# A change to a kernel

A Trainium2 kernel in raw Bass. Each change is traced through the code before it is run; then its result is given, and at the end why.

## The inputs

From the reference program:

~~~python
D_MODEL = 1024
BATCH = 1
SEQ = 512
DEPTH = 1
DEC_BATCH = 8
DEC_SEQ = 8
PAST_LEN = 4096
PAGE_SIZE = 128
N_META = 16
MLA_HEADS = 8
MLA_NOPE = 64
MLA_ROPE = 32
MLA_V = 64
MLA_KV_LORA = 256
MLA_Q_LORA = 768
MLA_SCALE = (MLA_NOPE + MLA_ROPE) ** -0.5
DSA_HEADS = 8
DSA_HEAD_DIM = 64
DSA_SCALE = DSA_HEAD_DIM ** -0.5
IDX_HEADS = 8
IDX_DIM = 64
TOPK_MAX = 256
D_FF = 2816
CONV_W = 3
ROPE_THETA = 10000.0
EPS = 1e-6
Q_BLOCK = 128
NEG_INF = -1e30
MIX_SIZES = (MLA_Q_LORA, MLA_KV_LORA, MLA_ROPE,
             DSA_HEADS * DSA_HEAD_DIM, DSA_HEADS * DSA_HEAD_DIM, DSA_HEADS * DSA_HEAD_DIM,
             IDX_HEADS * IDX_DIM, IDX_DIM, IDX_HEADS, D_MODEL, D_MODEL)
D_IN = (MLA_Q_LORA + MLA_KV_LORA + MLA_ROPE + 3 * DSA_HEADS * DSA_HEAD_DIM
        + IDX_HEADS * IDX_DIM + IDX_DIM + IDX_HEADS + 2 * D_MODEL)
kernel_name = 'mla_dsa_gated_hybrid_step'
~~~

The reference program's inputs, by name, type and shape:

~~~text
x_prompt: float32 [1, 512, 1024]
x_sample: float32 [8, 8, 1024]
cache_mla_ckv: float32 [1, 320, 128, 256]
cache_mla_kpe: float32 [1, 320, 128, 32]
cache_dsa_k: float32 [1, 320, 128, 8, 64]
cache_dsa_v: float32 [1, 320, 128, 8, 64]
cache_idx_k: float32 [1, 320, 128, 64]
state_ffn_conv: float32 [1, 8, 2, 2816]
page_table: int32 [8, 32]
meta_tokens: float32 [16, 1024]
norm1_g: float32 [1, 1024]
w_in: float32 [1, 1024, 5224]
g_q: float32 [1, 768]
g_kv: float32 [1, 256]
w_uq: float32 [1, 768, 8, 96]
w_uk: float32 [1, 256, 8, 64]
w_uv: float32 [1, 256, 8, 64]
w_br_a: float32 [1, 512, 1024]
w_br_b: float32 [1, 512, 1024]
w_o: float32 [1, 1024, 1024]
norm2_g: float32 [1, 1024]
w_ffn_g: float32 [1, 1024, 2816]
w_ffn_u: float32 [1, 1024, 2816]
ffn_conv_w: float32 [1, 3, 2816]
ffn_conv_b: float32 [1, 2816]
w_ffn_d: float32 [1, 2816, 1024]
final_g: float32 [1024]
~~~

## The kernel

This version passes the check below. Parts that the changes do not touch are left out, as marked.

~~~python
from contextlib import ExitStack
import numpy as np
import concourse.bass as bass
import concourse.mybir as mybir
F32 = mybir.dt.float32
I32 = mybir.dt.int32
U32 = mybir.dt.uint32
ACT = mybir.ActivationFunctionType
ALU = mybir.AluOpType
AX = mybir.AxisListType
D = 1024
KD = D // 128
NP = 528
NM = 16
NB = 8
NT = 8
NS = NB * NT
H = 8
# ... lines 19 to 21 left out
QL, KVL, PE_, HD = 768, 256, 32, 64
# ... lines 23 to 25 left out
NEG = -1e30
TAKEN = -3e38
DUMMY = 3e38
MLA_SCALE = 96.0 ** -0.5
DSA_SCALE = 64.0 ** -0.5
TOPK_P = 132
TOPK_S = 256
NTILE = 5
TW = [128, 128, 128, 128, 80]
NCOL = 592
LAST = 576
# ... lines 37 to 59 left out
        self.last = Last()
    def sem(self, signal):
        name = SHARED.get(signal, signal)
        if name not in self.sems:
            self.sems[name] = self.ctx.enter_context(self.nc.semaphore(name))
        return self.sems[name]
    def tick(self, signal, *key, by=1):
        name = SHARED.get(signal, signal)
        self.count[name] = self.count.get(name, 0) + by
        assert (signal, *key) not in self.now or not key, (signal, key)
        self.now[(signal, *key)] = self.count[name]
        self.last.sem, self.last.value = self.sem(signal), self.count[name]
        return by
    def upto(self, signal, *key):
        return 1 if self.values is None else self.values[(signal, *key)]
# ... lines 75 to 79 left out
class Region:
    def __init__(self, mem, start, end):
        self.mem, self.at, self.end = mem, start, end
    def take(self, *shape, dtype=F32):
        n = int(np.prod(shape))
        assert self.at + n <= self.end, ("SBUF", shape, self.at + n - self.end)
        v = self.mem[:, self.at:self.at + n]
        self.at += n
        if dtype is not F32:
            v = v.bitcast(dtype)
        if len(shape) == 2:
            v = v.rearrange("p (a b) -> p a b", a=shape[0])
        elif len(shape) == 3:
            v = v.rearrange("p (a b c) -> p a b c", a=shape[0], b=shape[1])
        elif len(shape) == 4:
            v = v.rearrange("p (a b c d) -> p a b c d", a=shape[0], b=shape[1], c=shape[2])
        return v
def token_cols(m):
    return slice(128 * m, 128 * m + TW[m])
def trunk(nc, I, O, scratch, events):
    ctx = ExitStack()
    with ctx:
        S = Signals(nc, ctx, events)
        sem, tick, upto, same, last = S.sem, S.tick, S.upto, S.same, S.last
        mem = ctx.enter_context(nc.sbuf_tensor("mem", [128, 53200], F32))
        PS = ctx.enter_context(nc.psum_tensor("PS", [128, 8, 512], F32))
        K = Region(mem, 0, 31000)
        ident = K.take(128)
# ... lines 108 to 115 left out
        w_i = K.take(5, 8)
        ptx = K.take(NB, dtype=I32)
        idx_row = K.take(NB, dtype=U32)
        idx_ckv = K.take(NB, 4, dtype=U32)[:, :, 0:2]
        small = K.take(64)
        wuv = K.take(2, 512)
        heads_at = K.at
        qT, kT, vm = K.take(H, NCOL), K.take(H, NP), K.take(5, 512)
        lent_end = K.at
        qiT, kiT = K.take(4, NCOL), K.take(NCOL)
        qb_at = K.at
        qbT, kbT, vb = K.take(4, NCOL), K.take(4, NCOL), K.take(5, 512)
        ql_s, qpe_s, qi_s = K.take(2, 512), K.take(512), K.take(512)
# ... lines 129 to 138 left out
        A = Region(mem, K.at, 53200)
# ... lines 140 to 151 left out
        slot_bias = T.take(TOPK_S)
        new_bias = T.take(8, 8)
        picks_at = A.at
# ... lines 155 to 182 stand in the diff
        dots_k = P.take(H, 128)
        sel_at = P.at
        p_sel = P.take(2, 64, 8)
# ... lines 186 to 192 left out
        wide_tri = mem[:, tables_at:tables_at + 640]
        S2 = Region(mem, picks_at, picks_at + ROW)
        s_sel, head_max, head_sum = S2.take(H, 128 + NS), S2.take(8), S2.take(8)
        C = Region(mem, K.at, rows_at)
# ... lines 197 to 201 left out
        kpe_raw = C2.take(1024)
# ... lines 203 to 206 left out
        fold = C.take(64)
# ... lines 208 to 210 left out
        o_rows = C3.take(KVL)
# ... lines 212 to 222 stand in the diff
        relu_i = mem[:, heads_at:heads_at + 2048].rearrange("p (a n) -> p a n", a=4)
        wb = mem[:, heads_at + 2048:heads_at + 2048 + NB * 72]
        wi_spread = mem[:, heads_at + 2688:heads_at + 2816]
# ... lines 226 to 265 left out
        units += [("gt", i) for i in range(len(gate_tiles))]
        gate_out = ckvT
        banks, before = {}, {}
# ... lines 269 to 310 left out
        turns = [(("h", m, j), None) for m in range(NTILE) for j in range(2)]
# ... lines 312 to 358 left out
                    sem(f"stored_{name}_p" + (str(m) if name == "kb" else "")),
# ... lines 360 to 362 left out
                    sem(f"stored_{name}_p" + (str(m) if name == "kb" else "")),
# ... lines 364 to 445 left out
            ins.then_inc(sem("turned_act"), tick("turned_act", *key))
# ... lines 447 to 469 left out
                        dve.wait_ge(sem("q_b_stored"), upto("q_b_stored", 0))
# ... lines 471 to 473 left out
                    sem("b_roped"), tick("b_roped", *u))
                if u == ("qi", 4):
                    dve.wait_ge(sem("b_roped"), upto("b_roped", *u))
# ... lines 477 to 526 left out
                pe.wait_ge(sem("b_roped"), upto("b_roped", *u))
# ... lines 528 to 567 left out
                pe.wait_ge(sem("turned_act"), upto("turned_act", "cq", m, 1))
# ... lines 569 to 574 left out
                pe.wait_ge(sem("turned_act"), upto("turned_act", "cq", 4, 2))
# ... lines 576 to 584 left out
                pe.wait_ge(sem("turned_act"), upto("turned_act", "wt", 0, 3))
                pe.wait_ge(sem("turned_act"), upto("turned_act", "uq", 4, 1))
# ... lines 587 to 630 left out
        def wait_stored(eng, name):
            if name == "kb":
                for m in range(NTILE):
                    eng.wait_ge(sem(f"stored_kb_p{m}"), upto(f"stored_kb_p{m}", m))
            else:
                eng.wait_ge(sem(f"stored_{name}_p"), upto(f"stored_{name}_p", 4))
# ... lines 637 to 642 left out
            eng.wait_ge(sem("b_roped"), upto("b_roped", "kb", 4))
            eng.wait_ge(sem("turned_act"), upto("turned_act", "kb", 4, 0))
# ... lines 645 to 658 left out
            ins.then_inc(sem("sturned"), tick("sturned", key))
        def act_sturn(act, key, dst, src):
            act.wait_ge(sem("sturned"), upto("sturned", key))
# ... lines 662 to 715 left out
            pe.wait_ge(sem("turned_act"), upto("turned_act", "sm", 3, 0))
# ... lines 717 to 719 left out
            pe.wait_ge(sem("turned_act"), upto("turned_act", "sm", 4, 0))
# ... lines 721 to 789 left out
        def gp_index_loads(gp, batches):
            ik_rows = I["cache_idx_k"].rearrange("l n (q r) d -> (l n q) (r d)", q=4)
            gp.wait_ge(sem("index_ready"), upto("index_ready"))
            for b in batches:
# ... lines 794 to 796 left out
                    gp.wait_ge(sem("ik_turned"), upto("ik_turned", (b - 5, 1), 1))
                gp.indirect_dma_start(ik_raw[b % 5], None, ik_rows,
                                      bass.IndirectOffsetOnAxis(ap=idx_row[:, b:b + 1], axis=0)).then_inc(
                    sem(f"ik_in{b % 5}"), tick(f"ik_in{b % 5}", b, by=16))
        def gp_latent_load(gp, n):
            kpe_rows = I["cache_mla_kpe"].rearrange("l n (q r) d -> (l n q) (r d)", q=4)
            ckv_rows = I["cache_mla_ckv"].rearrange("l n (q r) c -> (l n q) (r c)", q=8)
            b, j = n // 2, n % 2
            if j == 0:
                if b:
                    gp.wait_ge(sem("sturned"), upto("sturned", ("p", b - 1, 1)))
                gp.indirect_dma_start(kpe_raw, None, kpe_rows,
                                      bass.IndirectOffsetOnAxis(ap=idx_row[:, b:b + 1], axis=0)).then_inc(
                    sem("kpe_in"), tick("kpe_in", b, by=16))
            if n >= 4:
                gp.wait_ge(sem("latents_used"), upto("latents_used", 2 * (n - 4) + 1))
            gp.indirect_dma_start(slot_pairs[n % 4], None, ckv_rows,
                                  bass.IndirectOffsetOnAxis(ap=idx_ckv[:, b, j:j + 1], axis=0)).then_inc(
                sem(f"ckv_in{n % 4}"), tick(f"ckv_in{n % 4}", n, by=16))
        def sp_heads(sp):
            sp.wait_ge(sem("turned_act"), upto("turned_act", "uq", 4, 1))
            sp.dma_start(scratch["qi"], mem[:, lent_end:qb_at]).then_inc(sem("heads_stored"), tick("heads_stored", by=16))
            sp.dma_start(scratch["qT"], flat(qT)[0:96]).then_inc(sem("heads_stored"), tick("heads_stored", by=16))
            sp.wait_ge(sem("unit_act"), upto("unit_act", "kl", 0))
            sp.dma_start(scratch["kT"], flat(kT)[0:96]).then_inc(sem("heads_stored"), tick("heads_stored", by=16))
            sp.wait_ge(sem("unit_act"), upto("unit_act", "vm", 4))
            sp.dma_start(scratch["vm"][:, 0:2048], flat(vm)[:, 0:2048]).then_inc(
                sem("heads_stored"), tick("heads_stored", by=16))
            sp.dma_start(scratch["vm"][0:16, 2048:2560], flat(vm)[0:16, 2048:2560]).then_inc(
                sem("heads_stored"), tick("heads_stored", by=16))
        def sp_gates(sp):
            for b in range(NB):
                sp.dma_start(pages_q[8 * b:8 * b + 8, :], I["page_table"][b].partition_broadcast(8)).then_inc(
                    sem("tables_in"), tick("tables_in", by=16))
            for i, (j, ft) in enumerate(gate_tiles):
                sp.wait_ge(sem("unit_act"), upto("unit_act", "gt", i))
                sp.dma_start(scratch["gates"][:, j, ft, :], gate_out[:, i % 2, :]).then_inc(
# ... lines 834 to 848 stand in the diff
            sp.wait_ge(sem("q_b_stored"), upto("q_b_stored", 0))
# ... lines 850 to 853 left out
            sp.dma_start(flat(qT)[0:96], scratch["qT"]).then_inc(sem("heads_back"), tick("heads_back", by=16))
            sp.wait_ge(sem("latent_dots"), upto("latent_dots", NB - 1, 3))
            sp.dma_start(mem[:, lent_end:qb_at], scratch["qi"]).then_inc(sem("qi_back"), tick("qi_back", by=16))
            sp.dma_start(flat(kT)[0:96], scratch["kT"]).then_inc(sem("heads_back"), tick("heads_back", by=16))
            sp.dma_start(flat(vm)[:, 0:2048], scratch["vm"][:, 0:2048]).then_inc(
                sem("heads_back"), tick("heads_back", by=16))
            sp.dma_start(flat(vm)[0:16, 2048:2560], scratch["vm"][0:16, 2048:2560]).then_inc(
                sem("heads_back"), tick("heads_back", by=16))
            sp.wait_ge(sem("latents_used"), upto("latents_used", 4 * (NB - 1) + 3))
            sp.dma_start(vb[:, 0:4, :], O["new_v_p"][0, 0, 0:512].rearrange("(m p) h d -> p m (h d)", p=128)
# ... lines 864 to 869 stand in the diff
                slot = raw_slot(n).rearrange("p (j c) -> p j c", j=8)
# ... lines 871 to 874 left out
            def dots(b):
                pe.wait_ge(sem("kpe_in"), upto("kpe_in", b))
# ... lines 877 to 887 left out
                        wait_unit_read(pe, ("gt", len(gate_tiles) - 1))
# ... lines 889 to 970 left out
            for h in range(H):
                par = slice(64 * (h % 2), 64 * (h % 2) + 64)
# ... lines 973 to 984 left out
                                    start=f == 0, stop=f == 1)
# ... lines 986 to 991 stand in the diff
                row = row_scores[b % 2]
# ... lines 993 to 1079 left out
        def find_rows(dve, link, i):
# ... lines 1081 to 1117 left out
            else:
                link(dve.tensor_tensor(new_bias[q], same_b[q].unsqueeze(2).to_broadcast([NS, 8, 8]),
# ... lines 1120 to 1125 stand in the diff
            dve.tensor_tensor(fold, ident[:, 0:64], ident[:, 64:128], ALU.add).then_inc(
# ... lines 1127 to 1178 left out
        KEYS = [128, 256, 384, 512, NP]
        heads_of = lambda x: [x] if x[1] == 4 else [(x[0], x[1], 2 * x[2]), (x[0], x[1], 2 * x[2] + 1)]
        pair_of = lambda g: g if g[1] == 4 else (g[0], g[1], g[2] // 2)
        tile = lambda kind, m, n=range(4): [(kind, m, i) for i in n]
        quads = range(2)
        pairs_p = (tile("a", 4, quads) + tile("a", 0) + tile("b", 4, quads) + tile("a", 1) + tile("b", 0, range(2)) +
                   tile("a", 2) + tile("b", 0, range(2, 4)) + tile("a", 3) + tile("b", 1) + tile("b", 2) + tile("b", 3))
# ... lines 1186 to 1192 stand in the diff
        parts = [(ft, c) for ft in range(KD) for c in range(2)]
        parts_at = {late + 4 + n: parts[2 * n:2 * n + 2] for n in range(8)}
        part_cols = [slice(0, UP_A), slice(UP_A, NCOL)]
# ... lines 1196 to 1210 stand in the diff
            if n >= 2:
                pe_order.append(("weigh", pairs_p[n - 2]))
            for i in index_at.get(n, []):
                pe_order.append(("score", i))
            if n in parts_at:
# ... lines 1216 to 1226 stand in the diff
                singles += 1
            bank_before[g] = [e for e in (next((e for e in groups_p[:n][::-1] if b in banks_p[e]), None)
                                          for b in banks_p[g]) if e]
# ... lines 1230 to 1232 left out
        def q_cols(m):
            return slice(128 * m, 128 * m + 128) if m < 4 else slice(LAST, LAST + 16)
        def scores_at(g):
# ... lines 1236 to 1242 stand in the diff
            eng.wait_ge(sem("o_s_out"), upto("o_s_out", 0))
            eng.wait_ge(sem("picks_done"), upto("picks_done"))
        def pe_prompt(pe):
            phase_c_done(pe)
            def score(x):
# ... lines 1248 to 1255 left out
                for g in heads_of(x):
                    h = g[2]
                    par = slice(64 * (h % 2), 64 * (h % 2) + 64)
                    if kind == "i":
                        q, keys = qiT[par, h // 2, q_cols(m)], kiT[par, 0:KEYS[m]]
                    elif kind == "b":
                        q, keys = qbT[par, h // 2, q_cols(m)], kbT[par, h // 2, 0:KEYS[m]]
                    else:
                        q, keys = qT[0:96, h, q_cols(m)], kT[0:96, h, 0:KEYS[m]]
                    pe.matmul(scores_at(g)[:, 0:KEYS[m]], q, keys, start=True, stop=True).then_inc(
                        sem("scored_p"), tick("scored_p", g))
            def quad(x):
# ... lines 1268 to 1275 left out
                for to, key_cols in ((slice(0, 512), slice(0, 512)), (slice(512, NP), slice(last_col, last_col + 16))):
                    for c in range(4):
                        h = 4 * j + c
                        par = slice(64 * (h % 2), 64 * (h % 2) + 64)
                        at = NCOL * (h if kind == "a" else h // 2) + LAST
                        if kind == "i":
                            q, keys = mem[par, lent_end + at:lent_end + at + 32], kiT[par, key_cols]
                        elif kind == "b":
                            q, keys = mem[par, qb_at + at:qb_at + at + 32], kbT[par, h // 2, key_cols]
# ... lines 1285 to 1298 stand in the diff
                if n >= 3:
# ... lines 1300 to 1307 left out
            def turn_probs(g):
# ... lines 1309 to 1314 left out
            def weigh(x):
# ... lines 1316 to 1346 left out
            def turn_v(g):
# ... lines 1348 to 1350 left out
                for p in range(4):
                    ins = pe.transpose(PS[:, 3, 128 * p:128 * p + 128], v_sums[:, 128 * p:128 * p + 128], ident)
                ins.then_inc(sem("v_turned"), tick("v_turned", g))
            def weigh_rows(x):
# ... lines 1355 to 1361 stand in the diff
                v = rows[:, q % 5, :].rearrange("p (f n) -> p f n", f=2)
# ... lines 1363 to 1369 left out
            def part(x):
# ... lines 1371 to 1375 left out
                else:
                    before = parts[parts.index(x) - 1]
                    pe.wait_ge(sem("mixed"), upto("mixed", before[0], 0, before[1]))
# ... lines 1379 to 1382 left out
                                    start=k == 0, stop=k == 3)
# ... lines 1384 to 1390 stand in the diff
            act.copy(oT_a[:, :, 512:512 + NS], oT_s)
            act_sparse(act)
# ... lines 1393 to 1401 stand in the diff
                act.wait_ge(sem("masked"), upto("masked", g))
                p, st = probs[:, slot_p[g], 0:KEYS[g[1]]], stat_p[g]
                act.activation(p, p, ACT.Exp, bias=st[:, 0:1], scale=-1.0, accum_out=st[:, 2:3]).then_inc(
                    sem("exped_p"), tick("exped_p", g))
            def norm(g):
                act.wait_ge(sem("inverted_p"), upto("inverted_p", g))
                p = probs[:, slot_p[g], 0:KEYS[g[1]]]
                act.activation(p, p, ACT.Copy, scale=stat_p[g][:, 3:4]).then_inc(
                    sem("normed_a"), tick("normed_a", g))
            def out(g):
# ... lines 1412 to 1417 left out
                keys = min(KEYS[m], 512)
# ... lines 1419 to 1439 left out
            def rows_out(g):
                act.wait_ge(sem("v_turned"), upto("v_turned", g))
                for par in range(2):
                    r = slice(64 * par, 64 * par + 64)
# ... lines 1444 to 1451 stand in the diff
                        exp(g)
# ... lines 1453 to 1465 left out
                if x and x[0] == "a":
                    for g in heads_of(x):
                        norm(g)
# ... lines 1469 to 1503 stand in the diff
                weight = w_i[:, m, h:h + 1]
                acc = score_acc[:, 4:4 + keys]
                dve.wait_ge(sem("relu_p_done"), upto("relu_p_done", g))
                dve.wait_ge(last.sem, last.value)
# ... lines 1508 to 1513 left out
                ins.then_inc(sem("acc_done"), tick("acc_done", g))
# ... lines 1515 to 1519 left out
            def mask_scores(g):
                kind, m, h = g
                keys, n = KEYS[m], pair_no[pair_of(g)]
                if kind == "a" and m == 4:
                    mask = causal_last
# ... lines 1525 to 1530 left out
                dve.wait_ge(sem("scored_p"), upto("scored_p", g))
# ... lines 1532 to 1535 left out
                    sem("masked"), tick("masked", g))
# ... lines 1537 to 1545 left out
            def pick(m, h):
                keys = KEYS[m]
                rounds = TOPK_P // 8 + 1
                all_s = score_acc[:, 0:4 + keys]
                for _ in range(rounds * h // H, rounds * (h + 1) // H):
                    link(dve.max(top8_p, all_s))
                    link(dve.match_replace(all_s, top8_p, all_s, TAKEN))
                if h == H - 1:
# ... lines 1554 to 1562 stand in the diff
                if c == 0:
                    dve.wait_ge(sem(f"gates_in{i % 4}"), upto(f"gates_in{i % 4}", (ft, 0)))
                dve.wait_ge(sem("branch_dots"), upto("branch_dots", ft, 0, c))
# ... lines 1566 to 1578 stand in the diff
                for i in index_at.get(n, []):
                    for g in heads_of(i):
# ... lines 1581 to 1597 left out
        def score_rows(dve, q):
            dve.wait_ge(sem(f"rows_in{q % 5}"), upto(f"rows_in{q % 5}", "k", q))
            dve.wait_ge(sem("q_tok_in"), upto("q_tok_in"))
            dve.wait_ge(last.sem, last.value)
# ... lines 1602 to 1604 left out
            dve.wait_ge(last.sem, last.value)
            dve.tensor_reduce(dots_k[:, :, 2 * q:2 * q + 2].rearrange("p h t -> p t h"),
                              rows[:, q % 5, :].rearrange("p (t h d) -> p t h d", t=2, h=H), AX.X, ALU.add).then_inc(
                sem("k_scored"), tick("k_scored", q))
        def sp_prompt(sp):
            phase_c_done(sp)
# ... lines 1611 to 1621 stand in the diff
        def gp_gather(gp, name, q):
            pool_rows = I[f"cache_dsa_{name}"].rearrange("l n p h d -> (l n p) (h d)")
# ... lines 1624 to 1726 left out
            sp.wait_ge(sem("scored_p"), upto("scored_p", ("a", 3, H - 1)))
# ... lines 1728 to 2106 left out
        def _(gp):
            gp.dma_start(quarter, I["c_quarter"]).then_inc(sem("ptx_in"), tick("ptx_in", by=16))
            for b in range(NB):
                gp.dma_start(ptx[:, b:b + 1], bass.AP(I["page_table"].tensor, NPG * b, [[1, NPG], [0, 4]]),
                             allow_slow_non_contiguous=True).then_inc(sem("ptx_in"), tick("ptx_in", by=16))
# ... lines 2112 to 2120 left out
            gp.wait_ge(sem("b_roped"), upto("b_roped", "qb", 4))
            gp.dma_start(scratch["q_b"], tok[0:NS, units_tok[("qb", 4)]]).then_inc(
                sem("q_b_stored"), tick("q_b_stored", 0, by=16))
            for kind in ("kb", "vb"):
# ... lines 2125 to 2128 left out
                for m in range(NTILE):
                    if kind == "kb":
                        gp.wait_ge(sem("b_roped"), upto("b_roped", kind, m))
                        src, names = tok[:, units_tok[(kind, m)]], ("new_k_p", "new_k_s")
                    else:
                        gp.wait_ge(sem("unit_act"), upto("unit_act", kind, m))
                        src, names = vb[:, m, :], ("new_v_p", "new_v_s")
                    store_rows(gp, src, O[names[0]], O[names[1]], m, kind)
            for name in ("ki", "ckv", "kpe", "kb", "vb"):
                wait_stored(gp, name)
                gp.wait_ge(sem(f"stored_{name}_s"), upto(f"stored_{name}_s", 4))
            phase_a_done(gp)
# ... lines 2141 to 2150 left out
        def _(act):
            for m in range(NTILE):
                r = slice(0, TW[m])
                act.wait_ge(sem(f"x_in{m}"), upto(f"x_in{m}", m))
                act.activation(junk[r, 0:D], x_all[r, m, :], ACT.Square, accum_out=small[r, m:m + 1]).then_inc(
                    sem("x_squared"), tick("x_squared", m))
                act.wait_ge(sem("x_mean"), upto("x_mean", m))
                act.activation(small[r, 8 + m:9 + m], small[r, m:m + 1], ACT.Sqrt).then_inc(
                    sem("x_root"), tick("x_root", m))
            for i, u in enumerate(units + [None]):
# ... lines 2161 to 2166 stand in the diff
                    for key, _ in turns_of(units[i - 1]):
# ... lines 2168 to 2172 left out
        def _(dve):
# ... lines 2174 to 2205 left out
            for u in units:
                if u == ("cq", 0):
                    dve_index(dve, link)
                for _ in range(pick_plan.get(u, 0)):
# ... lines 2210 to 2217 stand in the diff
        @block.tensor
        def _(pe):
            pe.wait_ge(sem("ident_in"), upto("ident_in"))
            def turn(key, srcs, name="turned"):
                if turn_before[key]:
                    p = turn_before[key]
                    pe.wait_ge(sem("h_ready"), upto("h_ready", p)) if p[0] == "h" else pe.wait_ge(sem("turned_act"), upto("turned_act", *p))
# ... lines 2225 to 2237 left out
                        pe.wait_ge(sem("b_roped"), upto("b_roped", *v))
# ... lines 2239 to 2255 left out
            for i, u in enumerate(units + [None]):
                if u == ("cq", 0):
# ... lines 2258 to 2263 stand in the diff
                    for m in range(2, NTILE):
# ... lines 2265 to 2272 left out
    def link(ins):
        ins.then_inc(S.sem("chain_dve"), S.tick("chain_dve"))
        eng.wait_ge(S.last.sem, S.last.value)
# ... lines 2276 to 2278 left out
def flat(v):
    return v.rearrange("p a b -> p (a b)")
# ... lines 2281 to 2317 left out
    I = {n: nc.dram_tensor("in_" + n, a.shape, mybir.dt.from_np(a.dtype), kind="ExternalInput").ap()
         for n, a in arrays.items()}
# ... lines 2320 to 2332 left out
~~~

## The check

Each version is built for the chip and then run in the instruction-level simulator with its race detector on. The run must end, and the outputs must be finite and agree with the reference within bounds. A version can fail by a data race, a semaphore race, a deadlock, NaN or inf, wrong values, a read of memory that it has not written, or a refusal by the build. The simulator fills memory that was never written with NaN and refuses most reads of bytes that still belong to an earlier tile. The race detector takes semaphore waits and drains, with what follows from them, as order. Queue order serves between TensorE's matmuls and transposes, except in the row-tile case below; on another engine it does not order a compute instruction's write after an earlier compute instruction's read, whatever the distance. It also counts as data races, when nothing orders them, two engines on one PSUM bank and 32-partition quadrant, reads included; two matmuls from different row tiles of one tiling mode into one bank and quadrant; and two Pool instructions in which different Q7 cores both read or both write the same 16 partitions, the cores being counted from each operand's start partition. A wait on an engine's compute instruction covers its earlier compute instructions. Most reads of SBUF or PSUM bytes last written under another tensor's name are refused, padding included.

## Change 1, to the kernel above

~~~diff
--- before.py
+++ after.py
@@ -155,28 +155,27 @@
         HALF = PAST // 2
         ROW = HALF + NT
         pick_scores = mem[:, picks_at:picks_at + ROW]
-        assert picks_at + ROW <= 53200 - TOPK_S - 64
+        assert picks_at + ROW <= 53200 - TOPK_S - 64 and picks_at == A.at
         P = Region(mem, K.at, 53200 - TOPK_S - 64)
         oT_a, oT_b = P.take(4, NCOL), P.take(4, NCOL)
         P.take(112)
         score_acc = P.take(4 + NP)
         mask_last = P.take(NP)
         masks_at = P.at
-        mask_1, mask_3 = P.take(256), P.take(512)
+        P.take(256)
+        mask_3 = P.take(512)
         causal_last = mem[:, masks_at:masks_at + NP]
-        fold4 = flat(ql_s)[:, 0:128]
-        mask_of = {4: mask_last, 1: mask_1, 2: mask_last, 3: mask_3}
         probs = P.take(4, NP)
         probs_T = P.take(4, 512)
         relu_p = P.take(2, NP)
         vb_last = qpe_s
-        wi_last = P.take(8)[:, 0:2]
+        P.take(8)
         stat = P.take(6, 4)
         top8_p = P.take(8)
         rows_at = P.at
         rows = P.take(5, 1024)
         q_tok2 = P.take(512)
-        P.take(512)
+        mask_4 = P.take(NP)
         prod_at = P.at
         prod = P.take(1024)
         v_sums = prod[:, 512:1024]
@@ -212,11 +211,23 @@
         o_lat = prod.rearrange("p (a b) -> p a b", a=2)
         lat_new = qi_s.rearrange("p (a b) -> p a b", a=2)
         R = Region(mem, picks_at, picks_at + ROW)
-        own = mem[0:64, picks_at:picks_at + NB * NT].rearrange("p (b n) -> p b n", b=NB)
         low, up, keep, page_f, off_f = (R.take(TOPK_S) for _ in range(5))
         offset = R.take(TOPK_S, dtype=U32)
         pages_f = R.take(NPG)
         new_hit = R.take(8)
+        mask_1 = R.take(256)
+        own = R.take(NB, NT)[0:64]
+        mask_of = {4: mask_4, 1: mask_1, 2: mask_last, 3: mask_3}
+        G = Region(mem, heads_at, 53200)
+        G.at = A.at - 1024 - KVL - 1024 - 3 * 512 - 5 * 128 - 5 * 288 - 2 * QL
+        relu_4 = G.take(2, NP)
+        G.take(2 * QL + 5 * 288 - 2 * NP)
+        fold4, own_16 = G.take(128), G.take(16)
+        G.take(5 * 128 - 144)
+        relu_1 = G.take(H, 256)
+        G.take(512 + KVL)
+        acc_4, acc_1 = G.take(4 + NP), G.take(4 + 256)
+        wi_last, top8_own = small[:, 56:58], small[:, 48:56]
         x_end = heads_at + NTILE * D
         ik_raw = [mem[:, at:at + 2048] for at in (x_end, x_end + 2048, qb_at, qb_at + 2048, qb_at + 4096)]
         ikT = mem[:, qb_at + 6144:qb_at + 8192].rearrange("p (a n) -> p a n", a=4)
@@ -834,15 +845,21 @@
                     sem(f"gates_stored{i % 2}"), tick(f"gates_stored{i % 2}", i, by=16))
                 if i in (3, 7):
                     load_w(sp, f"g{i // 4 + 2}")
-                if i == 5:
+                if i == 1:
                     sp.wait_ge(sem("picks_done"), upto("picks_done"))
                     sp.dma_start(picked_up[0:NS], picked[NS:128]).then_inc(sem("upper_in"), tick("upper_in", by=16))
                     sp.dma_start(picked_at_up[0:NS], picked_at[NS:128]).then_inc(
                         sem("upper_in"), tick("upper_in", by=16))
+                    sp.wait_ge(sem("wi_zeroed"), upto("wi_zeroed"))
+                    for c in range(4):
+                        sp.dma_start(wi_last[32 * c:32 * c + 16], w_i[NS:NS + 16, 4, c:H:4],
+                                     allow_slow_non_contiguous=True).then_inc(
+                            sem("wi_last_in"), tick("wi_last_in", by=16))
+                    sp.wait_ge(sem("b_roped"), upto("b_roped", "kb", 4))
+                    sp.dma_start(wide_tri, I["c_wide_tri"]).then_inc(sem("mask_in"), tick("mask_in", by=16))
         def sp_sample(sp):
             phase_a_done(sp)
             gates_done(sp)
-            sp.dma_start(wide_tri, I["c_wide_tri"]).then_inc(sem("mask_in"), tick("mask_in", by=16))
             for b in range(NB):
                 sp.dma_start(lat_new[new_rows(b), b // 4, :], O["new_ckv_s"][0, b]).then_inc(
                     sem("lat_new_in"), tick("lat_new_in", by=16))
@@ -864,6 +881,8 @@
                          ).then_inc(sem("vb_back"), tick("vb_back", by=16))
         def pe_latent(pe):
             pe.wait_ge(sem("turned_act"), upto("turned_act", "kb", 4, 0))
+            pe.wait_ge(sem("fold_out"), upto("fold_out", ("f", 4, 0)))
+            pe.wait_ge(sem("relu_p_done"), upto("relu_p_done", ("i", 1, H - 1)))
             def turn(b, k):
                 n = 4 * b + k
                 pe.wait_ge(sem(f"ckv_in{n // 2 % 4}"), upto(f"ckv_in{n // 2 % 4}", n // 2))
@@ -986,6 +1005,7 @@
             ins.then_inc(sem("o_s_done"), tick("o_s_done", 0))
         def act_latent(act):
             phase_a_done(act)
+            act.wait_ge(sem("own_masks"), upto("own_masks"))
             wait_stored(act, "vb")
             act.wait_ge(sem("stored_vb_s"), upto("stored_vb_s", 4))
             def exp(b):
@@ -1120,6 +1140,106 @@
                                        new_hit[q].unsqueeze(1).to_broadcast([NS, 8, 8]), ALU.mult))
                 link(dve.tensor_scalar(new_bias[q], new_bias[q], 1.0, -NEG, ALU.subtract, ALU.mult))
                 link(dve.tensor_copy(slot_bias[NS:128, 0:128], slot_bias[q, 128:256]))
+        def own_scores(j):
+            return PS[:, 4 + 2 * j:6 + 2 * j, :].rearrange("p a b -> p (a b)")
+        def pe_own_index(pe, i):
+            if i == 2:
+                pe.wait_ge(sem("turned_act"), upto("turned_act", *turns[-1][0]))
+                for j in range(2):
+                    for to, key_cols in ((slice(0, 512), slice(0, 512)), (slice(512, NP), slice(LAST, LAST + 16))):
+                        for c in range(4):
+                            h = 4 * j + c
+                            par = slice(64 * (h % 2), 64 * (h % 2) + 64)
+                            at = lent_end + NCOL * (h // 2) + LAST
+                            ins = pe.matmul(own_scores(j)[32 * c:32 * c + 32, to], mem[par, at:at + 32],
+                                            kiT[par, key_cols], start=True, stop=True)
+                    ins.then_inc(sem("scored_p"), tick("scored_p", ("i", 4, j)))
+            elif i in (3, 4):
+                for h in range(4 * (i - 3), 4 * (i - 3) + 4):
+                    par = slice(64 * (h % 2), 64 * (h % 2) + 64)
+                    before = ("i", 4, h // 2) if h < 4 else ("i", 1, h - 4)
+                    pe.wait_ge(sem("relu_p_done"), upto("relu_p_done", before))
+                    pe.matmul(PS[:, 4 + h % 4, 0:256], qiT[par, h // 2, 128:256], kiT[par, 0:256],
+                              start=True, stop=True).then_inc(sem("scored_p"), tick("scored_p", ("i", 1, h)))
+            elif i == 8:
+                pe.wait_ge(sem("relu_p_done"), upto("relu_p_done", ("i", 1, 5)))
+                pe.wait_ge(sem("fold4_ready"), upto("fold4_ready"))
+                pe.wait_ge(sem("acc_done"), upto("acc_done", ("i", 4, 7)))
+                for c in (slice(0, 512), slice(512, NP)):
+                    ins = pe.matmul(own_scores(0)[:, c], fold4, acc_4[:, 4 + c.start:4 + c.stop], start=True, stop=True)
+                ins.then_inc(sem("scored_p"), tick("scored_p", ("f", 4, 0)))
+        def act_own_index(act, i):
+            if i == 2:
+                for j in range(2):
+                    act.wait_ge(sem("scored_p"), upto("scored_p", ("i", 4, j)))
+                    act.activation(relu_4[:, j, :], own_scores(j)[:, 0:NP], ACT.Relu, scale=0.125).then_inc(
+                        sem("relu_p_done"), tick("relu_p_done", ("i", 4, j)))
+            elif i in (3, 4):
+                if i == 3:
+                    wait_stored(act, "kb")
+                    act.wait_ge(sem("stored_kb_s"), upto("stored_kb_s", 4))
+                    act.wait_ge(sem("q_b_stored"), upto("q_b_stored", 0))
+                for h in range(4 * (i - 3), 4 * (i - 3) + 4):
+                    act.wait_ge(sem("scored_p"), upto("scored_p", ("i", 1, h)))
+                    act.activation(relu_1[:, h, :], PS[:, 4 + h % 4, 0:256], ACT.Relu, scale=0.125).then_inc(
+                        sem("relu_p_done"), tick("relu_p_done", ("i", 1, h)))
+        def dve_own_start(dve, link):
+            dve.memset(wi_last, 0.0).then_inc(sem("wi_zeroed"), tick("wi_zeroed"))
+            wait_stored(dve, "ki")
+            dve.wait_ge(sem("stored_ki_s"), upto("stored_ki_s", 4))
+            dve.tensor_tensor(fold4[:, 0:32], ident[:, 0:32], ident[:, 32:64], ALU.add)
+            link(dve.tensor_tensor(fold4[:, 32:64], ident[:, 64:96], ident[:, 96:128], ALU.add))
+            link(dve.tensor_tensor(fold4[:, 0:32], fold4[:, 0:32], fold4[:, 32:64], ALU.add))
+            link(dve.tensor_copy(fold4[:, 32:64], fold4[:, 0:32]))
+            dve.tensor_copy(fold4[:, 64:128], fold4[:, 0:64]).then_inc(sem("fold4_ready"), tick("fold4_ready"))
+        def dve_own_sums(dve, link):
+            dve.wait_ge(sem("wi_last_in"), upto("wi_last_in"))
+            acc = acc_4[:, 4:4 + NP]
+            for j in range(2):
+                dve.wait_ge(sem("relu_p_done"), upto("relu_p_done", ("i", 4, j)))
+                if j == 0:
+                    ins = dve.tensor_scalar(acc, relu_4[:, 0, :], wi_last[:, 0:1], None, ALU.mult)
+                else:
+                    ins = dve.scalar_tensor_tensor(out=acc, in0=relu_4[:, 1, :], scalar=wi_last[:, 1:2], in1=acc,
+                                                   op0=ALU.mult, op1=ALU.add)
+                ins.then_inc(sem("acc_done"), tick("acc_done", ("i", 4, 6 + j)))
+                dve.wait_ge(sem("acc_done"), upto("acc_done", ("i", 4, 6 + j)))
+        def dve_own_masks(dve, link):
+            def choose(all_s, mask, keys):
+                for _ in range(TOPK_P // 8 + 1):
+                    link(dve.max(top8_own, all_s))
+                    link(dve.match_replace(all_s, top8_own, all_s, TAKEN))
+                link(dve.tensor_scalar(mask[:, 0:keys], all_s[:, 4:4 + keys], -2e38, NEG, ALU.is_gt, ALU.mult))
+            dve.wait_ge(sem("mask_in"), upto("mask_in"))
+            for c in range(4):
+                ins = dve.tensor_copy(own_16[32 * c:32 * c + 32], wide_tri[0:32, 512:NP])
+            link(ins)
+            dve.wait_ge(sem("scored_p"), upto("scored_p", ("f", 4, 0)))
+            dve.memset(acc_4[:, 0:4], DUMMY)
+            dve.tensor_copy(acc_4[:, 4:516], own_scores(0)[:, 0:512])
+            dve.tensor_tensor(acc_4[:, 516:532], own_scores(0)[:, 512:NP], own_16, ALU.add).then_inc(
+                sem("fold_out"), tick("fold_out", ("f", 4, 0)))
+            dve.wait_ge(last.sem, last.value)
+            for name in ("ckv", "kpe"):
+                wait_stored(dve, name)
+                dve.wait_ge(sem(f"stored_{name}_s"), upto(f"stored_{name}_s", 4))
+            choose(acc_4, mask_4, NP)
+            link(dve.tensor_tensor(mask_4[:, 512:NP], mask_4[:, 512:NP], own_16, ALU.add))
+            acc = acc_1[:, 4:260]
+            for h in range(H):
+                dve.wait_ge(sem("relu_p_done"), upto("relu_p_done", ("i", 1, h)))
+                if h == 0:
+                    ins = dve.tensor_scalar(acc, relu_1[:, 0, :], w_i[:, 1, 0:1], None, ALU.mult)
+                else:
+                    ins = dve.scalar_tensor_tensor(out=acc, in0=relu_1[:, h, :], scalar=w_i[:, 1, h:h + 1], in1=acc,
+                                                   op0=ALU.mult, op1=ALU.add)
+                link(ins)
+            dve.memset(acc_1[:, 0:4], DUMMY)
+            link(dve.tensor_tensor(acc_1[:, 132:260], acc_1[:, 132:260], wide_tri[:, 512:640], ALU.add))
+            choose(acc_1, mask_1, 256)
+            dve.tensor_tensor(mask_1[:, 128:256], mask_1[:, 128:256], wide_tri[:, 512:640], ALU.add).then_inc(
+                sem("own_masks"), tick("own_masks"))
+            dve.wait_ge(sem("own_masks"), upto("own_masks"))
         def dve_latent(dve, link):
             phase_a_done(dve)
             dve.memset(flat3(qpe_z), 0.0).then_inc(sem("zeroed"), tick("zeroed"))
@@ -1186,7 +1306,7 @@
         pair_no = {x: n for n, x in enumerate(pairs_p)}
         slot_p = {g: 2 * (pair_no[x] % 2) + j for x in pairs_p for j, g in enumerate(heads_of(x))}
         stat_p = {g: stat[:, 2 * (pair_no[x] % 3) + j, :] for x in pairs_p for j, g in enumerate(heads_of(x))}
-        pick_at = {pair_no["a", host, i]: (m, i) for host, m in ((0, 4), (1, 1), (2, 2), (3, 3)) for i in range(4)}
+        pick_at = {pair_no["a", host, i]: (m, i) for host, m in ((0, 2), (1, 3)) for i in range(4)}
         v_cost = [{("a", 4): 0, ("b", 4): 4, ("a", 0): 6, ("b", 0): 3, ("a", 1): 6, ("b", 1): 5, ("a", 2): 7,
                    ("b", 2): 4, ("a", 3): 8, ("b", 3): 5}[x[0:2]] for x in pairs_p]
         late = pair_no["b", 1, 0]
@@ -1196,15 +1316,13 @@
         v_upto = [NS * sum(v_cost[:n + 1]) // sum(v_cost) for n in range(len(pairs_p))]
         v_step = {q: next(n for n in range(len(pairs_p)) if v_upto[n] > q) for q in range(NS)}
         index_at = {}
-        for hosts, m in ((tile("b", 4, quads), 1), (tile("b", 0, range(2)), 2), (tile("b", 0, range(2, 4)), 3)):
+        for hosts, m in ((tile("a", 4, quads), 2), (tile("b", 4, quads), 3)):
             for j, host in enumerate(hosts):
                 index_at[pair_no[host]] = [("i", m, 2 * j), ("i", m, 2 * j + 1)]
-        pe_order = [("quad", ("i", 4, j)) for j in quads]
+        pe_order = []
         for n, x in enumerate(pairs_p + [None] * 2):
             if x:
                 pe_order.append(("quad" if x[1] == 4 else "score", x))
-                if n == 0:
-                    pe_order.append(("fold", ("f", 4, 0)))
                 if n in parts_at:
                     pe_order.append(("part", parts_at[n][0]))
                 pe_order += [("v", (q,)) for q in range(NS) if v_step[q] == n]
@@ -1216,11 +1334,11 @@
                 pe_order.append(("part", parts_at[n][1]))
             if 1 <= n < len(pairs_p) + 1:
                 pe_order += [("turn", g) for g in heads_of(pairs_p[n - 1])]
-        groups_p = [g for what, x in pe_order if what in ("quad", "fold", "score") for g in heads_of(x)]
+        groups_p = [g for what, x in pe_order if what in ("quad", "score") for g in heads_of(x)]
         banks_p, bank_before, singles = {}, {}, 0
         for n, g in enumerate(groups_p):
             if g[1] == 4:
-                banks_p[g] = [0, 1] if g in (("i", 4, 1), ("f", 4, 0)) else [6, 7]
+                banks_p[g] = [0, 1] if g == ("a", 4, 1) else [6, 7]
             else:
                 ring = (0, 7) if g[0] == "b" and pair_no[pair_of(g)] >= late else (0, 6, 7)
                 banks_p[g] = [ring[singles % len(ring)]]
@@ -1236,7 +1354,7 @@
             b = banks_p[g]
             return PS[:, b[0], :] if len(b) == 1 else PS[:, b[0]:b[0] + 2, :].rearrange("p a b -> p (a b)")
         def group_read(eng, g):
-            name = {"i": "relu_p_done", "f": "fold_out"}.get(g[0], "masked")
+            name = "relu_p_done" if g[0] == "i" else "masked"
             eng.wait_ge(sem(name), upto(name, g))
         def phase_c_done(eng):
             eng.wait_ge(sem("o_s_done"), upto("o_s_done", 0))
@@ -1285,14 +1403,6 @@
                         else:
                             q, keys = mem[0:96, heads_at + at:heads_at + at + 32], kT[0:96, h, key_cols]
                         ins = pe.matmul(scores_at(x)[32 * c:32 * c + 32, to], q, keys, start=True, stop=True)
-                ins.then_inc(sem("scored_p"), tick("scored_p", x))
-            def fold(x):
-                for e in bank_before[x]:
-                    group_read(pe, e)
-                pe.wait_ge(sem("fold4_ready"), upto("fold4_ready"))
-                pe.wait_ge(sem("acc_done"), upto("acc_done", ("i", 4, 7)))
-                for c in (slice(0, 512), slice(512, NP)):
-                    ins = pe.matmul(scores_at(x)[:, c], fold4, score_acc[:, 4 + c.start:4 + c.stop], start=True, stop=True)
                 ins.then_inc(sem("scored_p"), tick("scored_p", x))
             def turn(t, srcs):
                 n = pturn_no[t]
@@ -1355,7 +1465,7 @@
                 q = x[0]
                 g, i = q // 4, q % 4
                 if q == 0:
-                    pe.wait_ge(sem("fold_out"), upto("fold_out", ("f", 4, 0)))
+                    pe.wait_ge(sem("masked"), upto("masked", ("a", 4, 1)))
                 if i == 0 and g:
                     pe.wait_ge(sem("v_sums_out"), upto("v_sums_out", g - 1))
                 pe.wait_ge(sem(f"rows_in{q % 5}"), upto(f"rows_in{q % 5}", "v", q))
@@ -1384,7 +1494,7 @@
                 ins.then_inc(sem("branch_dots"), tick("branch_dots", ft, 0, c))
             pe_sparse(pe)
             for kind, g in pe_order:
-                {"part": part, "quad": quad, "fold": fold, "score": score, "turn": turn_probs, "weigh": weigh, "v": weigh_rows}[kind](g)
+                {"part": part, "quad": quad, "score": score, "turn": turn_probs, "weigh": weigh, "v": weigh_rows}[kind](g)
             turn_v(NS // 4 - 1)
         def act_prompt(act):
             phase_c_done(act)
@@ -1393,9 +1503,8 @@
             def relu(g):
                 kind, m, h = g
                 act.wait_ge(sem("scored_p"), upto("scored_p", g))
-                if m < 4:
-                    last_i = {1: 4, 2: 1, 3: 2}[m]
-                    act.wait_ge(sem("acc_done"), upto("acc_done", ("i", m, h - 2) if h >= 2 else ("i", last_i, 6 + h)))
+                if h >= 2 or m == 3:
+                    act.wait_ge(sem("acc_done"), upto("acc_done", ("i", m, h - 2) if h >= 2 else ("i", 2, 6 + h)))
                 act.activation(relu_p[:, h % 2, 0:KEYS[m]], scores_at(g)[:, 0:KEYS[m]], ACT.Relu, scale=0.125).then_inc(
                     sem("relu_p_done"), tick("relu_p_done", g))
             def exp(g):
@@ -1444,8 +1553,6 @@
                     ins = act.copy(oT_b[r, :, 512 + 4 * g:516 + 4 * g],
                                    PS[r, 3, :].rearrange("p (q n) -> p n q", q=4)[:, par:par + 103:34, :])
                 ins.then_inc(sem("o_b_out"), tick("o_b_out", g))
-            for j in quads:
-                relu(("i", 4, j))
             for n, x in enumerate(pairs_p + [None] * 2):
                 if x:
                     for g in heads_of(x):
@@ -1469,35 +1576,10 @@
             rows_out(NS // 4 - 1)
         def dve_prompt(dve, link):
             phase_c_done(dve)
-            dve.memset(wi_last, 0.0).then_inc(sem("wi_zeroed"), tick("wi_zeroed"))
-            dve.wait_ge(sem("mask_in"), upto("mask_in"))
-            dve.tensor_tensor(fold4[:, 0:32], ident[:, 0:32], ident[:, 32:64], ALU.add)
-            link(dve.tensor_tensor(fold4[:, 32:64], ident[:, 64:96], ident[:, 96:128], ALU.add))
-            link(dve.tensor_tensor(fold4[:, 0:32], fold4[:, 0:32], fold4[:, 32:64], ALU.add))
-            dve.tensor_copy(fold4[:, 32:64], fold4[:, 0:32])
             link(dve.memset(causal_last[:, 0:512], 0.0))
-            dve.tensor_copy(fold4[:, 64:128], fold4[:, 0:64]).then_inc(sem("fold4_ready"), tick("fold4_ready"))
             for c in range(4):
                 ins = dve.tensor_copy(causal_last[32 * c:32 * c + 32, 512:NP], wide_tri[0:32, 512:NP])
             link(ins)
-            def sum_last(j):
-                dve.wait_ge(sem("wi_last_in"), upto("wi_last_in"))
-                acc = score_acc[:, 4:4 + NP]
-                dve.wait_ge(sem("relu_p_done"), upto("relu_p_done", ("i", 4, j)))
-                dve.wait_ge(last.sem, last.value)
-                r = relu_p[:, j, :]
-                if j == 0:
-                    ins = dve.tensor_scalar(acc, r, wi_last[:, 0:1], None, ALU.mult)
-                else:
-                    ins = dve.scalar_tensor_tensor(out=acc, in0=r, scalar=wi_last[:, 1:2], in1=acc, op0=ALU.mult,
-                                                   op1=ALU.add)
-                ins.then_inc(sem("acc_done"), tick("acc_done", ("i", 4, 6 + j)))
-            def fold_out(x):
-                dve.wait_ge(sem("scored_p"), upto("scored_p", x))
-                dve.memset(score_acc[:, 0:4], DUMMY)
-                dve.tensor_tensor(score_acc[:, 4:4 + NP], scores_at(x)[:, 0:NP], causal_last, ALU.add).then_inc(
-                    sem("fold_out"), tick("fold_out", x))
-                dve.wait_ge(last.sem, last.value)
             def sum_index(g):
                 kind, m, h = g
                 keys = KEYS[m]
@@ -1554,9 +1636,8 @@
                     mask = mask_of[m]
                     link(dve.tensor_scalar(mask[:, 0:keys], score_acc[:, 4:4 + keys], -2e38, NEG,
                                            ALU.is_gt, ALU.mult))
-                    d = min(128 * m, 512)
-                    own = causal_last[:, 512:NP] if m == 4 else wide_tri[:, 512:512 + keys - d]
-                    link(dve.tensor_tensor(mask[:, d:keys], mask[:, d:keys], own, ALU.add))
+                    d = 128 * m
+                    link(dve.tensor_tensor(mask[:, d:keys], mask[:, d:keys], wide_tri[:, 512:512 + keys - d], ALU.add))
             def mix_part(x):
                 ft, c = x
                 i = mix_no[ft, 0]
@@ -1566,13 +1647,9 @@
                 cols = part_cols[c]
                 dve.tensor_tensor(o_mixT[:, ft, cols], gates[:, i % 4, cols], PS[:, 6, 0:cols.stop - cols.start],
                                   ALU.mult).then_inc(sem("mixed"), tick("mixed", ft, 0, c))
-            for j in quads:
-                sum_last(j)
             for n, x in enumerate(pairs_p):
                 for g in heads_of(x):
                     mask_scores(g)
-                if n == 0:
-                    fold_out(("f", 4, 0))
                 if n in pick_at:
                     m, i = pick_at[n]
                     pick(m, 2 * i)
@@ -1611,11 +1688,6 @@
             wait_stored(sp, "vb")
             sp.dma_start(vb_last[0:16], O["new_v_p"][0, 0, 512:528].rearrange("l h d -> l (h d)")).then_inc(
                 sem("vb_last_in"), tick("vb_last_in", by=16))
-            sp.wait_ge(sem("wi_zeroed"), upto("wi_zeroed"))
-            for c in range(4):
-                sp.dma_start(wi_last[32 * c:32 * c + 16], w_i[NS:NS + 16, 4, c:H:4],
-                             allow_slow_non_contiguous=True).then_inc(
-                    sem("wi_last_in"), tick("wi_last_in", by=16))
         gather_times = [(5 * (n // 2 - 1) + 3 + n % 2 if n >= 4 else 0.5, n, None) for n in range(2, 2 * NB)]
         gather_times += [(0 if q < 2 else max(1, K_FROM + (q - 4) * (5 * NB - K_FROM) / NS), q, q) for q in range(NS)]
         gather_order = [x[1:] for x in sorted(gather_times, key=lambda x: (x[0], x[1]))]
@@ -2161,6 +2233,8 @@
                 if u == ("cq", 0):
                     act_turn(act, ("sm", 4, 0))
                     act_index(act)
+                if u and u[0] == "gt":
+                    act_own_index(act, u[1])
                 if u:
                     act_unit(act, u)
                 if i and u != ("cq", 0):
@@ -2210,8 +2284,12 @@
                     pick(dve, link, early)
                     early += 1
                 dve_unit(dve, link, u)
+            dve_own_start(dve, link)
             for i in range(FINDS):
                 find_rows(dve, link, i)
+                if i == 8:
+                    dve_own_sums(dve, link)
+            dve_own_masks(dve, link)
             dve_latent(dve, link)
             dve_prompt(dve, link)
             dve_merge(dve, link)
@@ -2258,6 +2336,8 @@
                     pe_index_turn(pe, index_steps[0])
                     unit_turns(("sm", 4))
                     pe_index(pe)
+                if u and u[0] == "gt":
+                    pe_own_index(pe, u[1])
                 if u:
                     pe_unit(pe, u)
                 if i == 1:
~~~

### Trace

1. Hunks in order.
- Layout: `P.take(512)` becomes `mask_4 = P.take(NP)`, so `prod`, `dots_k` and `p_sel` move by 16. `mask_1` and `own` move into `R`. `G` adds `relu_4`, `fold4`, `own_16`, `relu_1`, `acc_4`, `acc_1`. `wi_last` and `top8_own` go into `small`.
- SP: at gate 1 it waits `picks_done`, `wi_zeroed` and `b_roped`, and loads `wi_last` and `wide_tri`.
- `pe_latent` and `act_latent` gain waits.
- New PE, ACT and DVE functions work on PSUM banks 4 to 7.
- Prompt plan: `pick_at`, `index_at`, `banks_p` and the first row-weigh wait change; quad i, fold and `fold_out` go.
- Call sites: the engine loops call the new functions.

2. Sizes. `G.at` is A.at − (1024+256+1024+1536+640+1440+1536) = A.at − 7456. The takes are 1056+1920 = 2976, then 128+16+496 = 640, then 2048, 768, 532 and 260, total 7224. The last buffer ends 232 floats below A.at. `relu_4` needs 1056 of the 1536 in `2 * QL`, `fold4` and `own_16` sit in `5 * 128`, and `relu_1` covers `3 * 512` plus 512. The G buffers do not overlap one another.

3. `R` is five times 256, then 256, NPG, 8, 256 and 64. With NPG 32 (4096/128), `mask_1` is at offsets 1576 to 1832 and `own` at 1832 to 1896, inside ROW = 2056. Does `S2`, at the same base, overwrite `mask_1` in the sample branch? It takes 8·192+8+8 = 1552 floats, which ends below 1576. That closes it. Whether later prompt buffers reach this place lies in left-out lines.

4. `causal_last` spans 528 floats from `masks_at`, over the 256-float hole and 272 floats of `mask_3`. Is it read after `mask_3` is written? It serves kind a, m = 4, at n = 0 and 1. `mask_3` is written by the pick that ends at pair (a,1,3), n = 11. The b,4 groups take `mask_4`, so nothing is lost.

5. SP at gate 1. Can the cycle close? SP waits `wi_zeroed`, ticked after the DVE unit loop. SP loads g2 only at i = 3, so a DVE unit that waited for a late gate would hang. Gates are read out under `unit_act` by ACT, and no printed DVE line of the unit loop waits on a gate; `dve_unit` is left out. The next link is the DVE's find 8, then `dve_own_sums`, which waits `wi_last_in`. That DMA follows `wi_zeroed`, already given. `upper_in` comes before it on SP. No circle appears.

6. PE at gate 8 waits `acc_done` for (i,4,7). The DVE gives it after `relu_p_done` for both j, done by ACT at gate 2, before its gate 2 unit. ACT at gate 3 waits for the kb and q_b stores, which gp issues after `b_roped`. Gate 1 stores need only ACT at gate 1. The chain advances.

7. PSUM. At gate 2 the quad writes banks 4,5 for j = 0 and 6,7 for j = 1 after the last `turned_act`. Heads alternate row tiles by h % 2, but c gives each its own quadrant, so no two row tiles share bank and quadrant. At gate 3, h = 0 and 1 wait (i,4,0), and h = 2 and 3 wait (i,4,1): banks 4,5 and 6,7. At gate 4, h = 4 waits (i,1,0), the same bank 4; h = 7 waits (i,1,3), bank 7. The fold goes to banks 4,5 and waits (i,1,5), which on ACT covers (i,1,4). `pe_latent` then waits the fold's read and (i,1,7). The unit banks are left out; the wait on the last turn fits banks 4 to 7 being turn banks.

8. Operands. The lhsT is 32 columns from 576; for h//2 = 3 it ends 16 columns inside `kiT`, which is written. The garbage rows meet zero weights, because `wi_last` is cleared before rows 32c to 32c+16 arrive. `w_i[64:80, 4, c:8:4]` is [16,2], matching. `fold4` sums rows by residue mod 32 and replicates. DVE has one PSUM input per instruction. All legal.

9. DVE order. `fold4`'s first add is covered by the next `link`, whose wait covers earlier ones; the last copy follows a link. `acc_4` is rewritten after `scored_p` of the fold, so after PE's read. `memset(acc_1[:, 0:4])` is covered by the link after it. `choose` links each max and replace: 17 rounds take 136 = 132 + 4 dummies. The values match the old fold plus `causal_last`, whose first 512 columns are 0.

10. Could the q_tok load or gathers overwrite `relu_4`? `sp_sample` begins with `gates_done`, after PE gate 15, hence after `acc_done` (i,4,7). The gathers need found rows; their waits are left out, but `relu_4` is read at find 8. ACT's latent writes wait `own_masks`, and the DVE is past them itself. Placement of `kpe_raw` and the slots is left out. `small[:, 48:58]` also depends on unseen users.

11. Prompt. Index m = 2 is hosted at n = 0 and 1 and picked at n = 2 to 5. m = 3 is hosted at b,4 (n = 6, 7) and picked at n = 8 to 11. One `score_acc` therefore holds one m at a time. `relu` for m = 2, h < 2 has no earlier `relu_p` use in the prompt; m = 3, h < 2 waits (i,2,6+h). The reset of `score_acc[:, 0:4]` for m = 2 is in left-out lines of `sum_index`. The old m = 1 sum also started after a pick had replaced those dummies, so a reset per m existed there.

12. Banks at the start: a40 has 6,7; i2 heads 0 to 3 have 0,6,7,0; a41 has 0,1 and waits head 3's relu. Bank 1 goes next to the row weighing. With v_cost 0 for a,4, the first v comes at n = 2, and `weigh_rows` waits `masked` (a,4,1), the reader of bank 1. This closes.

13. Removed blocks and their waits. `mask_in` moved into `dve_own_masks`, before the prompt's `wide_tri` reads. The (i,4) quads leave the prompt. Is a `qi_back` wait stranded in `quad`? The first prompt reader of restored `qiT` is now `score` with m = 2. The wait's place is in left-out lines of `score` or `quad`, so this stays open.

14. Weighing. Printed lines show ordered handovers throughout. The riskiest new access is the row weighing into bank 1 after the quad (a,4,1), closed by `pe.wait_ge(sem("masked"), upto("masked", ("a", 4, 1)))`. Remaining risk is a race in unseen parts: the `qi_back` wait, the `small` columns, or memory shared with the early latent loads. The forecast is a pass, with a data race as the main alternative.

Verdict before the run: it passes the check (chance of passing: 66 in 100).

### Result

The version failed with a data race.

~~~text
RaceCondition: Single-core race (core 0)
READ(mem) without proper synchronization with prior op WRITE(mem) that updates kpe_in to 16, but this READ only waited on kpe_in >= 0. The prior op is SDMA packets on SWDGE queue 0 (qPoolDynamic) engines 0,1,2,3,4,5,6,7,8,9,10,11,12,13,14,15 (#42 on engine 0).
Prior Instruction I-419 :  PL DMACopy out=[dt.float32@mem_set+14583:[[53200, 128], [1, 1024]]] in=[dt.float32@in_cache_mla_kpe_set:[[1024, 1280], [1, 1024]], dt.uint32@mem_set+1167:[[53200, 128], [1, 1]], R[Pool_last_index_417]] queue=qPoolDynamic mode=Copy oob_is_err=True cce_op=AluOpType.bypass single_packet=False ant_dge_precooked=False  update:S[kpe_in]+=16
Current Instruction I-7956 :  PE Matmult out=[dt.float32@PS_set+264192:[[4096, 32], [1, 512]]] in=[dt.float32@mem_set+16183:[[53200, 64], [1, 512]], dt.float32@mem_set+14983:[[53200, 64], [1, 32]]] start_tensor_calc=True stop_tensor_calc=True tile_size=(64, 32) tile_position=(0, 64) 
~~~

## Trying a fix

The write is `gp_latent_load`'s first `kpe_in` gather, columns 14583 to 15607. The Matmult's moving operand starts at 16183, which is `kiT`, so `lent_end` is 16183 - 4*592 = 13815. Its stationary start, 14983, is 13815 + 592 + 576: head 2 of the quad that the change put into `pe_own_index` at gate 2. `kpe_raw` therefore lies on `qiT`. Formerly the prompt read these heads only after `qi_back`; now PE reads them at gates 2 to 4, while Pool's load with b = 0 waits for none of those reads. Pool must wait for PE's last read, `scored_p` of ("i", 1, 7), which covers the earlier matmuls. Placed before the first `kpe_in` gather, the wait also holds back Pool's later slot loads, which likely share this lent memory.

~~~diff
--- before.py
+++ after.py
@@ -817,4 +817,6 @@
                 if b:
                     gp.wait_ge(sem("sturned"), upto("sturned", ("p", b - 1, 1)))
+                else:
+                    gp.wait_ge(sem("scored_p"), upto("scored_p", ("i", 1, H - 1)))
                 gp.indirect_dma_start(kpe_raw, None, kpe_rows,
                                       bass.IndirectOffsetOnAxis(ap=idx_row[:, b:b + 1], axis=0)).then_inc(
~~~

The gather can overwrite `qiT` only after all eight m = 1 matmuls and the earlier quad have read it. The new wait could close a circle only if gates 0 to 4 need Pool work issued after this load; the printed stores that ACT needs at gate 3 likely precede it. The unseen unit code, the `small` columns and the row gathers over the G buffers may still hide a second fault, so a pass is likely but not sure. Chance of passing: 68 in 100.

The patched version passed the check.

The pass confirms that holding Pool's first `kpe_in` gather behind `scored_p` of ("i", 1, 7) closes this race without a deadlock; the patched version was not run on a chip. The patch cures the fault. The wait stands in Pool's program order, so it holds back the early latent loads and whatever else Pool issues behind it. The try's "must wait" for head 7 is stricter than this gather needs: heads 6 and 7 of m = 1 read from column 13815 + 3*592 + 128 = 15719, past the gather's end, so `scored_p` of ("i", 1, 5) would cover every PE read of the bytes it writes. The later head matters only for loads into the rest of `qiT`, whose placement is in left-out lines. The try also stated as fact that the prompt read `qiT` only after `qi_back`; that wait is in left-out lines too. `relu_p_done` of the same head would also serve, since that ACT read follows the matmul. "columns 14583 to 15607" is one too many: 1024 columns end at 15606. That the slots share lent memory stays a guess.

## Why change 1 failed

The deciding rule comes from the message and the code: the DMA's write and PE's read need a semaphore between them. Before the change, the printed index scores read `qiT` in the prompt, where SP's reload from `scratch["qi"]` had likely been waited for through `qi_back`, so Pool's early gather met only space that was lent out. A chip would be harmed too: the engines run unsynchronized, as the Trainium skill's big-picture page says, and the gather can replace query columns before PE reads them.

The trace in hindsight. Step 10 went wrong. It tested the `q_tok` load and the row gathers only against `relu_4` and wrote "Placement of `kpe_raw` and the slots is left out", and step 13 followed `qi_back` only into the prompt. No step asked who may write `qiT` during the gates, though step 8 worked out which columns the quad reads. That the region was free then was assumed.

The printed code spoke against it. `sp_heads` stores `mem[:, lent_end:qb_at]` to `scratch["qi"]`, and SP reloads it only after `latent_dots` of `NB - 1`, so the region is lent in between. The `gates_done` argument of step 10 concerns SP, not the Pool queue that issues this gather.

Step 14 was wrong too: its "Printed lines show ordered handovers throughout" does not fit `if b:`, which gives batch 0 no wait, and the row weighing into bank 1 was not the riskiest new access. The step did list memory shared with the early latent loads as a remaining risk.

The recounted sums of steps 2, 3 and 8 hold.

To carry over. When a change moves reads of a buffer to a time when its space is lent out and later reloaded, list every writer of the borrowed range, DMA on other queues included, and find for each the order that holds it behind the new last read of the bytes it writes.
